# Two-layer trunk: attention, gated convolution, SGU, pooling branches and MLP

A Trainium2 kernel in Tile, and a series of changes to it. Each change is traced through the code, then its result is given.

The kernel runs two layers over 640 columns of activations held as eight 128-partition tiles, and most fp32 matmul operands are split into a high and a low F32R part. SP streams weight slabs into the `raw` tag, `split` turns them into `wh` and `wl` tiles, and PE consumes them in the fixed sequence `ORDER`. PE and SP issue in program order under `manual_schedule`, while the other engines are ordered by data dependencies and priority. Inside `_weave`, the generator `fill` (convolution inputs and gates) alternates on PE with `attention`. Every tag of a pool has a fixed number of slots, and once all are taken a new tile waits until an older tile of its tag has had its last access.

## The inputs

The reference program's inputs, by name, type and shape:

~~~text
x_prompt: float32 [1, 128, 1024]
x_sample: float32 [1, 512, 1024]
cache_k: float32 [1, 2, 128, 2, 64]
cache_v: float32 [1, 2, 128, 2, 64]
c: float32 [1, 1024]
c_ctx: float32 [1024]
w_mod: float32 [2, 1024, 6144]
b_mod: float32 [2, 6144]
norm1_g: float32 [2, 1024]
w_in: float32 [2, 1024, 3328]
q_norm_g: float32 [2, 64]
k_norm_g: float32 [2, 64]
conv_w: float32 [2, 31, 512]
conv_b: float32 [2, 512]
conv_ln_g: float32 [2, 512]
conv_ln_b: float32 [2, 512]
pool_w: float32 [2, 4, 128, 128]
pool_scale: float32 [2, 512]
sgu_norm_g: float32 [2, 512]
sgu_w: float32 [2, 4, 128, 128]
sgu_b: float32 [2, 4, 128]
w_branch: float32 [2, 4, 512, 1024]
w_gate: float32 [2, 1024, 4096]
b_gate: float32 [2, 4096]
w_out: float32 [2, 1024, 1024]
norm2_g: float32 [2, 1024]
w_mlp_in: float32 [2, 1024, 4096]
w_mlp_out: float32 [2, 4096, 1024]
final_norm_g: float32 [1024]
~~~

## The kernel

This version passes the check below.

~~~python
from contextlib import ExitStack, contextmanager
import numpy as np
import concourse.bass as bass
import concourse.tile as tile
from concourse import mybir
from concourse._compat import with_exitstack
F32 = mybir.dt.float32
F32R = mybir.dt.float32r
AF = mybir.ActivationFunctionType
ALU = mybir.AluOpType
AX = mybir.AxisListType
P = 128
D = 1024
KC = D // P
DEPTH = 2
SEQ = 128
LAT = 512
T = SEQ + LAT
TH = T // 2
PAST = 128
NH, NKV, HD = 8, 2, 64
HE = HD // 2
CONV_W, CONV_K = 512, 31
PADC = CONV_K // 2
CB = PADC + SEQ + PADC + LAT + PADC
CO = SEQ + PADC + LAT
NG = 4
WINDOWS = (2, 4, 8, 16)
PP = 8
PB = PP + SEQ + PP + LAT + PP
DFF = 4096
EPS = 1e-6
GRID_W = 64
CONV_LATER = 6000
DMA_AHEAD = 4
FILL = 1.4
TCARGS = dict(schedule_with_timeline_sim=True)
SEGS = ((0, SEQ, 1), (SEQ, T, 0))
HALVES = ((0, TH), (TH, T))
P0 = 512 - TH
BR_ORDER = (0, 3, 2, 1)
def _order():
    r = [("q", i) for i in range(4)] + [("k", 0), ("v", 0)] + [("a", i) for i in range(8)]
    gate = lambda b: [("g", b, m) for m in range(8)]
    branch = lambda b: [("b", b, m) for m in range(4)]
    r += gate(0) + [("sv", i) for i in range(4)] + branch(0) + [("u", i) for i in range(4)]
    r += gate(3) + [("p", i) for i in range(4)] + branch(3)
    r += gate(2) + branch(2) + gate(1) + branch(1)
    r += [("o", m) for m in range(8)] + [("i", 0, j) for j in range(8)]
    for b in range(4):
        if b < 3:
            r += [("i", b + 1, j) for j in range(8)]
        r += [("f", b, m) for m in range(8)]
    return r
ORDER = _order()
NS = len(ORDER)
C_BMOD, C_N1, C_N2, C_BG = 0, 48, 56, 64
C_CW, C_CB, C_LG, C_LB, C_PS = 96, 220, 224, 228, 232
C_QE, C_QO, C_KG, C_KS, C_FG = 236, 237, 238, 239, 240
NC = 248
def _f(x):
    return x.bitcast(F32)
def _run(g):
    try:
        while True:
            next(g)
    except StopIteration as e:
        return e.value
def _weave(main, other, ratio):
    live, due = [main, other], 0.0
    while live:
        due += ratio
        while main in live and (due >= 1 or other not in live):
            due -= 1
            if next(main, StopIteration) is StopIteration:
                live.remove(main)
        if other in live and next(other, StopIteration) is StopIteration:
            live.remove(other)
@with_exitstack
def trunk(ctx, tc, a, o):
    nc = tc.nc
    vec, act, pool, pe, sp = nc.vector, nc.scalar, nc.gpsimd, nc.tensor, nc.sync
    uid = [0]
    def nm(s):
        uid[0] += 1
        return f"{s}{uid[0]}"
    def opened(name):
        return tc.tile_pool(name=name, bufs=1, reuse_waits="tile")
    cst = ctx.enter_context(tc.tile_pool(name="cst", bufs=1))
    wp = ctx.enter_context(tc.tile_pool(name="wp", bufs=1))
    hp = ctx.enter_context(tc.tile_pool(name="hp", bufs=1))
    sm = ctx.enter_context(tc.tile_pool(name="sm", bufs=1))
    ctx.enter_context(tc.manual_schedule(engines={mybir.EngineType.PE, mybir.EngineType.SP}))
    def maker(p, tag, bufs, width):
        def mk(n=width, dt=F32, base=tag):
            return p.tile([P, n], dt, tag=tag, bufs=bufs, padded_shape=[P, width], name=nm(base))
        return mk
    hslot = maker(hp, "h", 16, T)
    gx = maker(hp, "gx", 8, T)
    tmp = maker(hp, "tmp", 6, CB)
    acc = []
    @contextmanager
    def banks(**bufs):
        with tc.tile_pool(name=nm("acc"), bufs=1, space=bass.MemoryType.PSUM, reuse_waits="tile") as p:
            acc.append((p, bufs))
            yield
            acc.pop()
    def psum(tag):
        p, bufs = acc[-1]
        return p.tile([P, 512 if tag in ("pt", "po") else 1024], F32, tag=tag, bufs=bufs[tag], name=nm(tag))
    def small(n, dt=F32, bufs=16):
        return sm.tile([P, n], dt, tag=f"sm{n}", bufs=bufs, name=nm("sm"))
    def const(n, name, dt=F32):
        return cst.tile([P, n], dt, tag=name, name=name)
    @contextmanager
    def later(n):
        save = tc.cur_priority
        tc.cur_priority = save + n
        yield
        tc.cur_priority = save
    ident, ones_d, ones_c, ones_q, ones_k = (const(P, n) for n in ("ident", "ones_d", "ones_c", "ones_q", "ones_k"))
    pfix = const(NG * 32, "pfix")
    epsc = const(4, "epsc")
    cvec = const(2 * KC, "cvec")
    silu = const(KC * 32, "silu")
    modc = [const(96, f"mod{l}") for l in range(DEPTH)]
    lcol = [const(NC, f"cols{l}") for l in range(DEPTH)]
    bgh = const(32, "bgh")
    cw = const(4 * CONV_K, "cw")
    sp.dma_start(out=cvec, in_=a["cvec"])
    x = [gx(base="x") for _ in range(KC)]
    for c in range(KC):
        pool.dma_start(out=x[c], in_=a["x"][c])
    for l in range(DEPTH):
        pool.dma_start(out=lcol[l], in_=a["cols"][l])
    for t, n in ((ident, "ident"), (ones_q, "ones_q"), (ones_k, "ones_k"), (pfix, "pfix")):
        pool.dma_start(out=t, in_=a[n])
    for n, e in enumerate((EPS, HD * EPS)):
        vec.memset(epsc[:, n:n + 1], e)
    eps1, eps_q = (epsc[:, n:n + 1] for n in range(2))
    vec.memset(ones_d, 1.0 / D)
    vec.memset(ones_c, 1.0 / CONV_W)
    vec.memset(silu, 0.0)
    sv3 = silu.rearrange("p (k m) -> p k m", m=32)
    th, t2 = small(2 * KC), small(2 * KC)
    act.activation(th, cvec, AF.Tanh, scale=0.5)
    vec.scalar_tensor_tensor(t2, th, 1.0, cvec, ALU.add, ALU.mult)
    vec.tensor_scalar(sv3[:, :, 0:2], t2.rearrange("p (k s) -> p k s", s=2), 0.5, None, ALU.mult)
    qd = [tc.dram_tile([NH, 4, HE, T], F32, name=f"qd{l}") for l in range(DEPTH)]
    kd = [tc.dram_tile([2, P, T], F32, name=f"kd{l}") for l in range(DEPTH)]
    xd = tc.dram_tile([KC, P, T], F32, name="xd")
    order = [(l, s) for l in range(DEPTH) for s in range(NS)]
    nxt = {"dma": 0, "split": 0, "use": 0}
    raws, ready = {}, {}
    split_on = [vec]
    def raw_tile():
        return wp.tile([P, 1024], F32, tag="raw", bufs=3, name=nm("raw"))
    def split(src, mk, n, eng=None, mkl=None):
        h, lo = mk(n, F32R, "h"), (mkl or mk)(n, F32R, "l")
        act.activation(h, src, AF.Copy)
        (eng or vec).tensor_tensor(lo, src, _f(h), ALU.subtract)
        return h, lo
    wh_, wl_ = maker(wp, "wh", 3, 1024), maker(wp, "wl", 3, 1024)
    def advance(i):
        last = len(order) - 1
        while nxt["dma"] <= min(i + DMA_AHEAD, last):
            l, s = order[nxt["dma"]]
            r = raw_tile()
            sp.dma_start(out=r, in_=a["slabs"][l, s])
            raws[nxt["dma"]] = r
            nxt["dma"] += 1
        while nxt["split"] <= min(i + 2, last):
            n = nxt["split"]
            ready[n] = split(raws.pop(n), wh_, 1024, split_on[0], wl_)
            nxt["split"] += 1
    def use(*key):
        i = nxt["use"]
        assert ORDER[order[i][1]] == key, (key, ORDER[order[i][1]])
        nxt["use"] += 1
        advance(i)
        return tuple(w.rearrange("p (k c) -> p k c", c=P) for w in ready.pop(i))
    def step(v, w, kk, xk, first, last):
        (wh, wl), (xh, xl) = w, xk
        for pi, (w_, x_) in enumerate(((wh, xh), (wh, xl), (wl, xh))):
            for c0, c1 in HALVES:
                pe.matmul(v[:, c0:c1], w_[:, kk, :], x_[:, c0:c1], start=first and pi == 0, stop=last and pi == 2)
    def mtile(w, acts, k0=0):
        v = psum("ps")[:, P0:P0 + T]
        for k, xk in enumerate(acts):
            step(v, w, k0 + k, xk, k == 0, k == len(acts) - 1)
            yield
        return v
    def mtiles(keys, acts):
        vs = [psum(t)[:, P0:P0 + T] for t in ("ps", "ps", "sc")]
        ws = [use(*key) for key in keys]
        for k, xk in enumerate(acts):
            for v, w in zip(vs, ws):
                step(v, w, k, xk, k == 0, k == len(acts) - 1)
            yield
        return vs
    def mm3(dst, w, xk, first, last):
        (wh, wl), (xh, xl) = w, xk
        pe.matmul(dst, wh, xh, start=first, stop=False)
        pe.matmul(dst, wh, xl, start=False, stop=False)
        pe.matmul(dst, wl, xh, start=False, stop=last)
    def rstd_from(v, n, eps_t, eps, mk):
        r, u = mk(n, F32, "r"), mk(n, F32, "u")
        act.activation(r, v, AF.Abs_reciprocal_sqrt, bias=eps_t)
        vec.scalar_tensor_tensor(u, r, -0.5, r, ALU.mult, ALU.mult)
        vec.scalar_tensor_tensor(u, v, eps, u, ALU.add, ALU.mult)
        vec.scalar_tensor_tensor(r, u, 1.5, r, ALU.add, ALU.mult)
        return r
    def colsum(ones, src, n=T):
        hn = (n + 1) // 2
        v = psum("sc")[:, 512 - hn:512 - hn + n]
        for c0, c1 in ((0, hn), (hn, n)):
            pe.matmul(v[:, c0:c1], ones, src[:, c0:c1], start=True, stop=True)
        return v
    def sumsq(acc, xk, n, mk):
        q = mk(n, F32, "sq")
        act.activation(q, xk, AF.Square)
        if acc is None:
            return q
        vec.tensor_tensor(acc, acc, q, ALU.add)
        return acc
    def mod3(l, v):
        return modc[l].rearrange("p (v c s) -> p v c s", v=6, s=2)[:, v]
    def mod_steps(l, g):
        loads = [(k, j) for k in range(KC) for j in range(2)]
        got = {}
        def fetch(n):
            if n < len(loads):
                k, j = loads[n]
                got[n] = raw_tile()
                sp.dma_start(out=got[n], in_=a["w_mod"][l, k * P:(k + 1) * P, (2 * g + j) * D:(2 * g + j + 1) * D])
        fetch(0)
        yield
        t = psum("pt")
        for n, (k, j) in enumerate(loads):
            fetch(n + 1)
            r = got.pop(n)
            for hh in range(2):
                q = 2 * j + hh
                pe.matmul(t[32 * q:32 * q + 32], sv3[:, k, :], r[:, hh * 512:(hh + 1) * 512], start=k == 0, stop=k == KC - 1)
            yield
        rows = tmp(512)
        act.activation(rows, t, AF.Copy)
        yield
        tr = psum("pt")
        for nb in range(4):
            pe.transpose(tr[:, nb * P:(nb + 1) * P], rows[:, nb * P:(nb + 1) * P], ident)
        tv = tr.rearrange("p (n q m) -> p q n m", q=4, m=32)
        bm = lcol[l][:, C_BMOD:C_BMOD + 48].rearrange("p (v c) -> p v c", v=6)
        for q in range(4):
            v, c0 = 2 * g + q // 2, (q % 2) * 4
            vec.tensor_tensor(mod3(l, v)[:, c0:c0 + 4, :], tv[:, q, :, 0:2],
                              bm[:, v, c0:c0 + 4, None].to_broadcast([P, 4, 2]), ALU.add)
        yield
    side = []
    def tick():
        while side:
            if next(side[0], StopIteration) is not StopIteration:
                return
            side.pop(0)
    def flush():
        while side:
            tick()
    def scale_of(l, v, cg):
        s3 = small(2 * KC).rearrange("p (c s) -> p c s", s=2)
        vec.scalar_tensor_tensor(s3, mod3(l, v), 1.0, lcol[l][:, cg:cg + KC, None].to_broadcast([P, KC, 2]), ALU.add, ALU.mult)
        return s3
    def normed(ss, av, bv):
        r = rstd_from(colsum(ones_d, ss), T, eps1, EPS, tmp)
        out = []
        for c in range(KC):
            h0 = tmp(T)
            h, lo = hslot(T, F32R), hslot(T, F32R)
            for c0, c1, s in SEGS:
                vec.scalar_tensor_tensor(h0[:, c0:c1], x[c][:, c0:c1], av[:, c, s:s + 1], r[:, c0:c1], ALU.mult, ALU.mult)
            for c0, c1, s in SEGS:
                act.activation(h[:, c0:c1], h0[:, c0:c1], AF.Identity, bias=bv[:, c, s:s + 1])
            for c0, c1, s in SEGS:
                vec.scalar_tensor_tensor(lo[:, c0:c1], h0[:, c0:c1], bv[:, c, s:s + 1], _f(h)[:, c0:c1], ALU.add, ALU.subtract)
            out.append((h, lo))
        return out
    def qk(l, h, ap):
        lc = lcol[l]
        pt_ = maker(ap, "p", 6, T)
        rC, rS = gx(), gx()
        pool.dma_start(out=rC, in_=a["rope"][0])
        pool.dma_start(out=rS, in_=a["rope"][1])
        pr, sq = {}, {}
        def take_q(i, v):
            grp, e = divmod(i, 2)
            pr[i] = tmp(T)
            act.activation(pr[i], v, AF.Copy, scale=lc[:, (C_QE, C_QO)[e]:(C_QE, C_QO)[e] + 1])
            sq[grp] = sumsq(sq.get(grp), v, T, pt_)
        def rope_q(grp):
            r = rstd_from(colsum(ones_q, sq[grp]), T, eps_q, HD * EPS, pt_)
            cr, sr = gx(), gx()
            vec.tensor_tensor(cr, rC, r, ALU.mult)
            vec.tensor_tensor(sr, rS, r, ALU.mult)
            for e in range(2):
                m1, m2 = gx(), gx()
                vec.tensor_tensor(m1, pr[2 * grp], (cr, sr)[e], ALU.mult)
                vec.tensor_tensor(m2, pr[2 * grp + 1], (sr, cr)[e], ALU.mult)
                vec.tensor_tensor(m1, m1, m2, (ALU.subtract, ALU.add)[e])
                for part, y in enumerate(split(m1, pt_, T)):
                    pool.dma_start(out=qd[l][4 * grp:4 * grp + 4, 2 * part + e], in_=_f(y))
        for i, v in enumerate((yield from mtiles([("q", 0), ("q", 1), ("q", 2)], h))):
            take_q(i, v)
        v = yield from mtile(use("q", 3), h)
        take_q(3, v)
        rope_q(0)
        v = yield from mtile(use("k", 0), h)
        kp, kq = tmp(T), tmp(T)
        ss = sumsq(None, v, T, pt_)
        act.activation(kp, v, AF.Copy)
        rope_q(1)
        v = yield from mtile(use("v", 0), h)
        r = rstd_from(colsum(ones_k, ss), T, eps1, EPS, pt_)
        vec.tensor_tensor(kp, kp, r, ALU.mult)
        for b in range(2):
            pool.dma_start(out=kq[64 * b:64 * b + 64], in_=kp[64 - 64 * b:128 - 64 * b])
        vec.scalar_tensor_tensor(kp, kp, lc[:, C_KG:C_KG + 1], rC, ALU.mult, ALU.mult)
        pool.dma_start(out=o["nk"][l], in_=kp[:, 0:SEQ])
        vec.scalar_tensor_tensor(kq, kq, lc[:, C_KS:C_KS + 1], rS, ALU.mult, ALU.mult)
        vec.tensor_tensor(kp[0:64], kp[0:64], kq[0:64], ALU.subtract)
        vec.tensor_tensor(kp[64:128], kp[64:128], kq[64:128], ALU.add)
        for part, y in enumerate(split(kp, pt_, T)):
            pool.dma_start(out=kd[l][part], in_=_f(y))
        ks = [[ap.tile([P, T + PAST], F32R, tag="kk", bufs=4, name=nm("kk")) for _ in range(2)] for _ in range(NKV)]
        for kv in range(NKV):
            ck = tmp(PAST)
            pool.dma_start(out=ck, in_=a["ck"][l, kv])
            act.activation(ks[kv][0][:, T:], ck, AF.Copy)
            vec.tensor_tensor(ks[kv][1][:, T:], ck, _f(ks[kv][0])[:, T:], ALU.subtract)
            for part in range(2):
                src = kd[l][part].rearrange("(e v i) t -> v e i t", e=2, v=2)[kv]
                for rep in range(2):
                    pool.dma_start(out=_f(ks[kv][part])[64 * rep:64 * rep + 64, 0:T], in_=src)
        vf = tmp(T)
        act.activation(vf, v, AF.Copy)
        pool.dma_start(out=o["nv"][l], in_=vf[:, 0:SEQ])
        vt = ap.tile([P, 6 * 256], F32R, tag="vt", bufs=1, name=nm("vt"))
        v5, f5 = (z.rearrange("p (b v q d) -> p b v q d", b=6, v=2, q=2) for z in (vt, _f(vt)))
        cv = tmp(P)
        pool.dma_start(out=cv, in_=a["cv"][l])
        c3 = cv.rearrange("p (v d) -> p v d", v=2)
        for kv in range(NKV):
            act.activation(v5[:, 5, kv, 0, :], c3[:, kv, :], AF.Copy)
            vec.tensor_tensor(v5[:, 5, kv, 1, :], c3[:, kv, :], f5[:, 5, kv, 0, :], ALU.subtract)
        def v_rows():
            pt = psum("sc")
            for b in range(5):
                pe.transpose(pt[:, b * P:(b + 1) * P], vf[:, b * P:(b + 1) * P], ident)
            pv = pt[:, 0:T].rearrange("p (b v d) -> p b v d", b=5, v=2)
            for kv in range(NKV):
                act.activation(v5[:, 0:5, kv, 0, :], pv[:, :, kv, :], AF.Copy)
                vec.tensor_tensor(v5[:, 0:5, kv, 1, :], pv[:, :, kv, :], f5[:, 0:5, kv, 0, :], ALU.subtract)
        return ks, vt.rearrange("p (b v m) -> p b v m", b=6, v=2), v_rows
    def attention(l, ks, vt, ap, bo):
        pt_ = maker(ap, "p", 6, T)
        hmk, lmk = maker(ap, "pth", 3, 512), maker(ap, "ptl", 3, 512)
        qt_ = maker(ap, "q", 2, T)
        parts = {}
        def scores(hd, q):
            kh, kl = ks[hd // 4]
            out = parts.setdefault(hd, [])
            for qt in range(4):
                v = psum("sc")[:, P0:P0 + T]
                lq = q[:, SEQ + qt * P:SEQ + (qt + 1) * P]
                for pi, kk in enumerate((kh, kl)):
                    for c0, c1 in HALVES:
                        pe.matmul(v[:, c0:c1], lq, kk[:, SEQ + c0:SEQ + c1], start=pi == 0, stop=pi == 1)
                nmax, s_, p_ = small(1), small(1), pt_()
                vec.tensor_reduce(nmax, v, axis=AX.X, op=ALU.max, negate=True)
                act.activation(p_, v, AF.Exp, bias=nmax, accum_out=s_)
                vec.reciprocal(s_, s_)
                vec.tensor_scalar(p_, p_, s_, None, ALU.mult)
                out.append(p_)
                yield
        def values(hd, ps_):
            pp = []
            po = None
            for j in range(6):
                if j < 5:
                    pt = psum("pt")
                    for qt in range(4):
                        pe.transpose(pt[:, qt * P:(qt + 1) * P], ps_[qt][:, j * P:(j + 1) * P], ident)
                    pp.append(split(pt, hmk, 512, None, lmk))
                if j > 0:
                    if po is None:
                        po = psum("po")
                    for pi in range(2):
                        pe.matmul(po, vt[:, j, hd // 4, :], pp[j - 1][pi], start=j == 1 and pi == 0, stop=j == 5 and pi == 1)
                yield
            merge(po, 0, T - SEQ, hd, SEQ)
        def merge(po, b0, n, hd, c0):
            hf = slice(64 * (hd % 2), 64 * (hd % 2) + 64)
            t = tmp(512)
            act.activation(t[0:64, 0:n], po[64:128, b0:b0 + n], AF.Copy)
            s_ = tmp(512)
            vec.tensor_tensor(s_[hf, 0:n], po[0:64, b0:b0 + n], t[0:64, 0:n], ALU.add)
            bh, bl = bo[hd // 2]
            act.activation(bh[hf, c0:c0 + n], s_[hf, 0:n], AF.Copy)
            last[0] = vec.tensor_tensor(bl[hf, c0:c0 + n], s_[hf, 0:n], _f(bh)[hf, c0:c0 + n], ALU.subtract).ins
        def context(kv):
            kh, kl = ks[kv]
            q = qt_(512, F32R)
            pool.dma_start(out=_f(q).rearrange("p (h t) -> p h t", h=4),
                           in_=qd[l][4 * kv:4 * kv + 4].rearrange("h e i t -> (e i) h t")[:, :, 0:SEQ])
            v = psum("sc")[:, 0:512]
            for i in range(4):
                for pi, kk in enumerate((kh, kl)):
                    pe.matmul(v[:, i * P:(i + 1) * P], q[:, i * P:(i + 1) * P], kk[:, 0:SEQ], start=pi == 0, stop=pi == 1)
            yield
            v3 = v.rearrange("p (h t) -> p h t", h=4)
            nmax, s_, p_ = small(4), small(4), pt_(512)
            vec.tensor_reduce(nmax, v3, axis=AX.X, op=ALU.max, negate=True)
            for i in range(4):
                act.activation(p_[:, i * P:(i + 1) * P], v[:, i * P:(i + 1) * P], AF.Exp, bias=nmax[:, i:i + 1], accum_out=s_[:, i:i + 1])
            vec.reciprocal(s_, s_)
            p3 = p_.rearrange("p (h t) -> p h t", h=4)
            vec.tensor_tensor(p3, p3, s_[:, :, None].to_broadcast([P, 4, P]), ALU.mult)
            yield
            yield
            pt = psum("pt")
            for i in range(4):
                pe.transpose(pt[:, i * P:(i + 1) * P], p_[:, i * P:(i + 1) * P], ident)
            pp = split(pt, hmk, 512, None, lmk)
            yield
            yield
            po = psum("po")
            for pi in range(2):
                pe.matmul(po, vt[:, 0, kv, :], pp[pi], start=pi == 0, stop=pi == 1)
            for i in range(4):
                merge(po, i * P, P, 4 * kv + i, 0)
            yield
        def fetch(hd):
            q = qt_(T, F32R)
            pool.dma_start(out=_f(q), in_=qd[l][hd])
            return q
        def steps(g, n):
            for _ in range(n):
                try:
                    next(g)
                except StopIteration as e:
                    return e.value
                yield
        q = fetch(0)
        cur = scores(0, q)
        yield from steps(cur, 4)
        for hd in range(NH):
            done = parts[hd]
            if hd + 1 < NH:
                q = fetch(hd + 1)
                cur = scores(hd + 1, q)
                yield from steps(cur, 2)
            yield from values(hd, done)
            if hd + 1 < NH:
                yield from steps(cur, 2)
        yield from context(0)
        yield from context(1)
    def conv_in(l, c, h, cv):
        g = yield from mtile(use("a", 2 * c), h)
        t = tmp(T)
        act.activation(t, g, AF.Tanh, scale=0.5)
        v = yield from mtile(use("a", 2 * c + 1), h)
        b = cv(CB)
        for p0, p1 in ((0, PADC), (PADC + SEQ, 2 * PADC + SEQ), (CB - PADC, CB)):
            pool.memset(b[:, p0:p1], 0.0)
        for c0, c1, b0 in ((0, SEQ, PADC), (SEQ, T, 2 * PADC + SEQ)):
            vec.scalar_tensor_tensor(b[:, b0:b0 + c1 - c0], t[:, c0:c1], 1.0, v[:, c0:c1], ALU.add, ALU.mult)
        return b
    def conv_taps(l, c, b, cv):
        y = cv(CO)
        vec.tensor_scalar(y, b[:, 0:CO], cw[:, c * CONV_K:c * CONV_K + 1], lcol[l][:, C_CB + c:C_CB + c + 1], ALU.mult, ALU.add)
        for j in range(1, CONV_K):
            vec.scalar_tensor_tensor(y, b[:, j:j + CO], cw[:, c * CONV_K + j:c * CONV_K + j + 1], y, ALU.mult, ALU.add)
        return y
    def conv_out(l, ys, bo, mk):
        lc = lcol[l]
        s = mk(CO)
        vec.tensor_tensor(s, ys[0], ys[1], ALU.add)
        for y in ys[2:]:
            vec.tensor_tensor(s, s, y, ALU.add)
        yield
        m = colsum(ones_c, s, CO)
        ss = None
        for y in ys:
            vec.tensor_tensor(y, y, m, ALU.subtract)
            ss = sumsq(ss, y, CO, mk)
        yield
        r = rstd_from(colsum(ones_c, ss, CO), CO, eps1, EPS, mk)
        hg = small(2 * NG)
        vec.tensor_scalar(hg, lc[:, C_LG:C_LG + 2 * NG], 0.5, None, ALU.mult)
        for c, y in enumerate(ys):
            vec.tensor_tensor(y, y, r, ALU.mult)
            t = mk(CO)
            act.activation(t, y, AF.Tanh, scale=hg[:, c:c + 1], bias=hg[:, NG + c:NG + c + 1])
            vec.tensor_scalar(y, y, hg[:, c:c + 1], hg[:, NG + c:NG + c + 1], ALU.mult, ALU.add)
            z = mk(T)
            for c0, c1, b0 in ((0, SEQ, 0), (SEQ, T, SEQ + PADC)):
                n = c1 - c0
                vec.scalar_tensor_tensor(z[:, c0:c1], t[:, b0:b0 + n], 1.0, y[:, b0:b0 + n], ALU.add, ALU.mult)
            bo.append(split(z, bslot[0], T))
    def gelu2(v, n):
        q, t = tmp(n), tmp(n)
        act.activation(q, v, AF.Square)
        vec.tensor_scalar(q, q, 0.044715, 1.0, ALU.mult, ALU.add)
        vec.tensor_tensor(q, q, v, ALU.mult)
        act.activation(t, q, AF.Tanh, scale=float(np.sqrt(2.0 / np.pi)))
        vec.scalar_tensor_tensor(q, t, 1.0, v, ALU.add, ALU.mult)
        return q
    def sgu_v(l, h, mk):
        ac = [psum(t) for t in ("sc", "pt", "po", "ps")]
        dst = [ac[0][:, 0:512], ac[0][:, 512:1024], ac[1], ac[2], ac[3][:, 0:512]]
        gr, sb, wr = mk(512), mk(512), mk(512)
        for t, n in ((gr, "sgu_g"), (wr, "sgu_w"), (sb, "sgu_b")):
            pool.dma_start(out=t, in_=a[n][l])
        sw = split(wr, mk, 512)
        for s in range(4):
            wh, wl = (w.rearrange("p k c -> p (k c)") for w in use("sv", s))
            for b in range(5):
                for kk in range(2):
                    k = 2 * s + kk
                    hh, hl = (z[:, b * P:(b + 1) * P] for z in h[k])
                    ws = slice(kk * 512, (kk + 1) * 512)
                    for pi, (x_, w_) in enumerate(((hh, wh), (hh, wl), (hl, wh))):
                        pe.matmul(dst[b], x_, w_[:, ws], start=k == 0 and pi == 0, stop=k == KC - 1 and pi == 2)
                yield
        vs, s_ = [], small(5)
        for b in range(5):
            q = gelu2(dst[b], 512)
            g, t = mk(512), tmp(512)
            vec.tensor_copy(g, q)
            act.activation(t, q, AF.Square, accum_out=s_[:, b:b + 1])
            vs.append(g)
        vec.tensor_scalar(s_, s_, 1.0 / CONV_W, 4 * EPS, ALU.mult, ALU.add)
        r, u = small(5), small(5)
        act.activation(r, s_, AF.Abs_reciprocal_sqrt)
        vec.scalar_tensor_tensor(u, r, -0.5, r, ALU.mult, ALU.mult)
        vec.tensor_tensor(u, u, s_, ALU.mult)
        vec.scalar_tensor_tensor(r, u, 1.5, r, ALU.add, ALU.mult)
        vn = []
        for b in range(5):
            vec.scalar_tensor_tensor(vs[b], vs[b], r[:, b:b + 1], gr, ALU.mult, ALU.mult)
            vn.append(split(vs[b], mk, 512))
        return vn, sw, sb
    def sgu_out(g, vn, sw, sb, h):
        v = yield from mtile(use("u", g), h)
        us = gelu2(v, T)
        t = psum("sc")
        cs = slice(g * P, (g + 1) * P)
        for b in range(5):
            mm3(t[:, b * P:(b + 1) * P], tuple(z[:, cs] for z in vn[b]), tuple(z[:, cs] for z in sw), True, True)
        y = tmp(T)
        y3, t3 = (z.rearrange("p (b i) -> p b i", i=P) for z in (y, t[:, 0:T]))
        vec.tensor_tensor(y3, t3, sb[:, None, cs].to_broadcast([P, 5, P]), ALU.add)
        vec.scalar_tensor_tensor(y, y, 0.5, us, ALU.mult, ALU.mult)
        return split(y, bslot[0], T)
    def pool_in(g, h, mk):
        v = yield from mtile(use("p", g), h)
        b = tmp(PB)
        for p0, p1 in ((0, PP), (PP + SEQ, 2 * PP + SEQ), (PB - PP, PB)):
            pool.memset(b[:, p0:p1], 0.0)
        parts = ((0, SEQ, PP), (SEQ, T, 2 * PP + SEQ))
        for c0, c1, b0 in parts:
            act.activation(b[:, b0:b0 + c1 - c0], v[:, c0:c1], AF.Copy)
        w = WINDOWS[g]
        cur, n, st = b, PB, 1
        bufs = [tmp(PB), tmp(PB)]
        while st < w:
            n -= st
            nx = bufs[0]
            pool.tensor_tensor(nx[:, 0:n], cur[:, 0:n], cur[:, st:st + n], ALU.add)
            cur, st = nx, 2 * st
            bufs.reverse()
        off = PP - w // 2
        fx = pfix[:, g * 32:(g + 1) * 32]
        for f0, b0 in ((0, 0), (8, SEQ - 8), (16, SEQ + PP), (24, SEQ + PP + LAT - 8)):
            pool.tensor_tensor(cur[:, off + b0:off + b0 + 8], cur[:, off + b0:off + b0 + 8], fx[:, f0:f0 + 8], ALU.mult)
        z = tmp(T)
        for c0, c1, b0 in parts:
            o0 = b0 - PP + off
            vec.scalar_tensor_tensor(z[:, c0:c1], cur[:, o0:o0 + c1 - c0], 1.0 / w, b[:, b0:b0 + c1 - c0], ALU.mult, ALU.subtract)
        return split(z, mk, T)
    def pool_out(l, zs, pw):
        out = []
        for g in range(NG):
            v = yield from mtile([w.rearrange("p (g d) -> p g d", g=NG) for w in pw], [zs[g]], k0=g)
            h, lo = bslot[0](T, F32R), bslot[0](T, F32R)
            sc = lcol[l][:, C_PS + g:C_PS + g + 1]
            act.activation(h, v, AF.Copy, scale=sc)
            vec.scalar_tensor_tensor(lo, v, sc, _f(h), ALU.mult, ALU.subtract)
            out.append((h, lo))
        return out
    def gate(bi, m, h, gs):
        v = yield from mtile(use("g", bi, m), h)
        g = gx()
        act.activation(g, v, AF.Tanh, scale=0.5, bias=bgh[:, bi * 8 + m:bi * 8 + m + 1])
        gs.append(g)
    def branch(bi, gs, br, merged, mg):
        for mp in range(4):
            w = use("b", bi, mp)
            for m in (2 * mp, 2 * mp + 1):
                v = yield from mtile(w, br, k0=4 * (m % 2))
                if merged[m] is None:
                    merged[m] = mg()
                    vec.scalar_tensor_tensor(merged[m], gs[m], 1.0, v, ALU.add, ALU.mult)
                else:
                    vec.scalar_tensor_tensor(gs[m], gs[m], 1.0, v, ALU.add, ALU.mult)
                    pool.tensor_tensor(merged[m], merged[m], gs[m], ALU.add)
                tick()
    def gates(bi, h):
        gs = []
        for m in range(KC):
            _run(gate(bi, m, h, gs))
            tick()
        return gs
    def residual(xc, v, gv, c):
        for c0, c1, s in SEGS:
            vec.scalar_tensor_tensor(xc[:, c0:c1], v[:, c0:c1], gv[:, c, s:s + 1], xc[:, c0:c1], ALU.mult, ALU.add)
    bslot, last = [None], [None]
    ss = None
    for c in range(KC):
        ss = sumsq(ss, x[c], T, tmp)
    main = ExitStack()
    main.enter_context(banks(ps=2, sc=1, pt=1, po=1))
    side.append(mod_steps(0, 0))
    flush()
    for l in range(DEPTH):
        lc = lcol[l]
        h = normed(ss, scale_of(l, 1, C_N1), mod3(l, 0))
        vec.tensor_scalar(bgh, lc[:, C_BG:C_BG + 32], 0.5, None, ALU.mult)
        vec.tensor_scalar(cw, lc[:, C_CW:C_CW + 4 * CONV_K], 0.5, None, ALU.mult)
        split_on[0] = pool
        with opened(f"mx{l}") as mx:
            bslot[0] = maker(mx, "bo", 8, T)
            cv = maker(mx, "cv", 5, CB)
            merged, gs, ys = [None] * KC, [], []
            with opened(f"at{l}") as ap:
                ks, vt, v_rows = _run(qk(l, h, ap))
                for c in range(2):
                    ys.append(_run(conv_in(l, c, h, cv)))
                v_rows()
                at = [(bslot[0](T, F32R), bslot[0](T, F32R)) for _ in range(4)]
                def fill():
                    for c in range(2, 4):
                        ys.append((yield from conv_in(l, c, h, cv)))
                    for m in range(KC):
                        yield from gate(0, m, h, gs)
                main.close()
                with banks(ps=1, sc=1, pt=3, po=1):
                    _weave(fill(), attention(l, ks, vt, ap, at), FILL)
                main.enter_context(banks(ps=2, sc=1, pt=1, po=1))
            with later(CONV_LATER), tc.issue_after(last[0]):
                ys = [conv_taps(l, c, b, cv) for c, b in enumerate(ys)]
            with opened(f"mg{l}") as mgp:
                mg = maker(mgp, "mg", 8, T)
                with opened(f"sg{l}") as gp:
                    mk = maker(gp, "v", 15, 512)
                    vn, sw, sb = _run(sgu_v(l, h, mk))
                    _run(branch(0, gs, at, merged, mg))
                    sg = [_run(sgu_out(g, vn, sw, sb, h)) for g in range(NG)]
                side.extend([mod_steps(l, 1), mod_steps(l, 2)])
                gs = gates(3, h)
                with opened(f"pl{l}") as gp:
                    mk = maker(gp, "z", 8, T)
                    zs = [_run(pool_in(g, h, mk)) for g in range(NG)]
                    wmk = maker(gp, "pw", 3, 512)
                    wr = wmk(512)
                    pool.dma_start(out=wr, in_=a["pool_w"][l])
                    pw = split(wr, wmk, 512)
                    _run(branch(3, gs, sg, merged, mg))
                    gs = gates(2, h)
                    po = _run(pool_out(l, zs, pw))
                    _run(branch(2, gs, po, merged, mg))
                with opened(f"co{l}") as gp:
                    co = []
                    steps = conv_out(l, ys, co, maker(gp, "c", 8, CO))
                    next(steps)
                    gs = []
                    for m in range(KC):
                        _run(gate(1, m, h, gs))
                        tick()
                        if m in (0, 2):
                            next(steps, None)
                    _run(branch(1, gs, co, merged, mg))
                flush()
                g1 = small(2 * KC).rearrange("p (c s) -> p c s", s=2)
                vec.tensor_scalar(g1, mod3(l, 2), 0.5, None, ALU.mult)
                x = [gx(base="x") for _ in range(KC)]
                for c in range(KC):
                    pool.dma_start(out=x[c], in_=(a["x"] if l == 0 else xd)[c])
                mh = [split(m, hslot, T) for m in merged]
        split_on[0] = vec
        ss = None
        for m in range(KC):
            residual(x[m], _run(mtile(use("o", m), mh)), g1, m)
            ss = sumsq(ss, x[m], T, tmp)
        h = normed(ss, scale_of(l, 4, C_N2), mod3(l, 3))
        with opened(f"ml{l}") as mp:
            fslot = maker(mp, "f", 32, T)
            def relu2(v):
                r = tmp(T)
                act.activation(r, v, AF.Relu)
                vec.tensor_tensor(r, r, r, ALU.mult)
                return split(r, fslot, T)
            def mlp_in(b):
                out = []
                if b == 0:
                    out += [relu2(v) for v in _run(mtiles([("i", 0, j) for j in range(3)], h))]
                for j in range(len(out), 8):
                    out.append(relu2(_run(mtile(use("i", b, j), h))))
                return out
            f = mlp_in(0)
            if l + 1 < DEPTH:
                side.append(mod_steps(l + 1, 0))
            ss = None
            for b in range(4):
                fn = mlp_in(b + 1) if b < 3 else None
                for m in range(KC):
                    residual(x[m], _run(mtile(use("f", b, m), f)), mod3(l, 5), m)
                    tick()
                    if b == 3:
                        ss = sumsq(ss, x[m], T, tmp)
                        if l + 1 < DEPTH:
                            pool.dma_start(out=xd[m], in_=x[m])
                f = fn
        flush()
    r = rstd_from(colsum(ones_d, ss), T, eps1, EPS, tmp)
    main.close()
    for c in range(KC):
        y = tmp(T)
        vec.scalar_tensor_tensor(y, x[c], lcol[0][:, C_FG + c:C_FG + c + 1], r, ALU.mult, ALU.mult)
        sp.dma_start(out=o["y"][c], in_=y)
def _kslab(w):
    k = w.shape[0] // P
    return w.reshape(k, P, w.shape[1]).transpose(1, 0, 2).reshape(P, -1)
def _slab(key, w):
    kind, i2 = key[0], 2 * np.arange(HE)
    o1 = NH * HD
    o2 = o1 + P
    o3 = o2 + P
    o4 = o3 + 2 * CONV_W
    o5 = o4 + 512
    if kind == "g":
        c = key[1] * D + key[2] * P
        return _kslab(w["w_gate"][:, c:c + P])
    if kind == "b":
        return np.concatenate([_kslab(w["w_branch"][key[1]][:, m * P:(m + 1) * P]) for m in (2 * key[2], 2 * key[2] + 1)], axis=1)
    if kind == "o":
        return _kslab(w["w_out"][:, key[1] * P:(key[1] + 1) * P])
    if kind == "i":
        c = key[1] * 1024 + key[2] * P
        return _kslab(w["w_mlp_in"][:, c:c + P])
    if kind == "f":
        return _kslab(w["w_mlp_out"][key[1] * 1024:(key[1] + 1) * 1024, key[2] * P:(key[2] + 1) * P])
    n = key[1]
    if kind == "sv":
        return _kslab(w["w_in"][2 * n * P:(2 * n + 2) * P, o5 + 512:o5 + 1024])
    cols = {
        "q": lambda: np.concatenate([h * HD + i2 + n % 2 for h in range(4 * (n // 2), 4 * (n // 2) + 4)]),
        "k": lambda: np.concatenate([o1 + kv * HD + i2 + e for e in range(2) for kv in range(2)]),
        "v": lambda: np.arange(o2, o3),
        "a": lambda: o3 + (CONV_W if n % 2 == 0 else 0) + (n // 2) * P + np.arange(P),
        "p": lambda: o4 + n * P + np.arange(P),
        "u": lambda: o5 + n * P + np.arange(P),
    }[kind]()
    return _kslab(w["w_in"][:, cols])
def _slabs(w):
    return np.stack([_slab(k, w) for k in ORDER])
def _col(v):
    return np.asarray(v).reshape(-1, P).T
def _cols(l, i):
    t = np.zeros((P, NC), np.float32)
    t[:, C_BMOD:C_BMOD + 48] = _col(i["b_mod"][l])
    t[:, C_N1:C_N1 + 8] = _col(i["norm1_g"][l])
    t[:, C_N2:C_N2 + 8] = _col(i["norm2_g"][l])
    t[:, C_BG:C_BG + 32] = _col(i["b_gate"][l])
    t[:, C_CW:C_CW + 124] = i["conv_w"][l].reshape(CONV_K, 4, P).transpose(2, 1, 0).reshape(P, -1)
    t[:, C_CB:C_CB + 4] = _col(i["conv_b"][l])
    t[:, C_LG:C_LG + 4] = _col(i["conv_ln_g"][l])
    t[:, C_LB:C_LB + 4] = _col(i["conv_ln_b"][l])
    t[:, C_PS:C_PS + 4] = _col(i["pool_scale"][l])
    qg, kg = i["q_norm_g"][l], i["k_norm_g"][l]
    t[:, C_QE] = np.tile(qg[0::2], 4)
    t[:, C_QO] = np.tile(qg[1::2], 4)
    t[:, C_KG] = np.concatenate([kg[0::2]] * 2 + [kg[1::2]] * 2)
    t[:, C_KS] = np.concatenate([kg[1::2]] * 2 + [kg[0::2]] * 2)
    t[:, C_FG:C_FG + 8] = _col(i["final_norm_g"])
    return t
def _shape_constants():
    n = np.arange(LAT)
    inv = np.float32(10000.0) ** (-np.arange(0, HE, 2, dtype=np.float32) / np.float32(HE))
    ang = np.concatenate([(n // GRID_W).astype(np.float32)[:, None] * inv,
                          (n % GRID_W).astype(np.float32)[:, None] * inv], axis=1)
    rope = np.zeros((2, P, T), np.float32)
    rope[0, :, :SEQ] = 1.0
    rope[0, :, SEQ:] = np.tile(np.cos(ang).T, (4, 1))
    rope[1, :, SEQ:] = np.tile(np.sin(ang).T, (4, 1))
    fix = np.ones((P, NG, 32), np.float32)
    for g, w in enumerate(WINDOWS):
        for f0, n_, t0 in ((0, SEQ, 0), (8, SEQ, SEQ - 8), (16, LAT, 0), (24, LAT, LAT - 8)):
            t = np.arange(t0, t0 + 8)
            cnt = np.clip(t - w // 2 + w, 0, n_) - np.clip(t - w // 2, 0, n_)
            fix[:, g, f0:f0 + 8] = (w / cnt).astype(np.float32)
    p = np.arange(P)
    oq = (p[:, None] // 32 == p[None] // 32).astype(np.float32)
    ok = ((p[:, None] // 32) % 2 == (p[None] // 32) % 2).astype(np.float32) / HD
    return {"rope": rope, "pfix": fix.reshape(P, -1), "ones_q": oq, "ones_k": ok, "ident": np.eye(P, dtype=np.float32)}
def _arrays(i):
    x = np.concatenate([i["x_prompt"][0].T, i["x_sample"][0].T], axis=1)
    r = {"x": x.reshape(KC, P, T)}
    r["cvec"] = np.stack([_col(i["c"][0]), _col(i["c_ctx"])], axis=2).reshape(P, -1)
    r["w_mod"] = i["w_mod"]
    ws = ("w_in", "w_gate", "w_branch", "w_out", "w_mlp_in", "w_mlp_out")
    r["slabs"] = np.stack([_slabs({k: i[k][l] for k in ws}) for l in range(DEPTH)])
    r["cols"] = np.stack([_cols(l, i) for l in range(DEPTH)])
    ck = i["cache_k"][0].transpose(0, 2, 3, 1).reshape(DEPTH, NKV, HE, 2, PAST).transpose(0, 1, 3, 2, 4)
    r["ck"] = np.concatenate([ck, ck], axis=2).reshape(DEPTH, NKV, P, PAST)
    r["cv"] = i["cache_v"][0].reshape(DEPTH, PAST, P)
    r["sgu_g"] = np.repeat(i["sgu_norm_g"][:, None, :], P, axis=1)
    r["sgu_w"] = i["sgu_w"].transpose(0, 3, 1, 2).reshape(DEPTH, P, 512)
    r["sgu_b"] = np.repeat(i["sgu_b"].reshape(DEPTH, 1, 512), P, axis=1)
    r["pool_w"] = i["pool_w"].transpose(0, 2, 1, 3).reshape(DEPTH, P, 512)
    r.update(_shape_constants())
    return {k: np.ascontiguousarray(v) for k, v in r.items()}
_OUTS = {"y": (KC, P, T), "nk": (DEPTH, P, SEQ), "nv": (DEPTH, P, SEQ)}
def kernel(**inputs):
    import concourse.bacc as _bacc
    from concourse.bass_utils import run_bass_kernel_spmd as _run
    arrays = {f"in_{k}": v for k, v in _arrays({k: np.asarray(v) for k, v in inputs.items()}).items()}
    nc = _bacc.Bacc("TRN2", target_bir_lowering=False, num_devices=1)
    a = {k[3:]: nc.dram_tensor(k, v.shape, mybir.dt.from_np(v.dtype), kind="ExternalInput").ap() for k, v in arrays.items()}
    o = {k: nc.dram_tensor(f"out_{k}", s, F32, kind="ExternalOutput").ap() for k, s in _OUTS.items()}
    with tile.TileContext(nc, **TCARGS) as tc:
        trunk(tc, a, o)
    r = _run(nc, [arrays], core_ids=[0]).results[0]
    y = r["out_y"].reshape(D, T).T
    nk = r["out_nk"].reshape(DEPTH, 2, NKV, HE, SEQ).transpose(0, 4, 2, 3, 1).reshape(1, DEPTH, SEQ, NKV, HD)
    nv = r["out_nv"].reshape(DEPTH, NKV, HD, SEQ).transpose(0, 3, 1, 2)[None]
    return y[None, :SEQ], y[None, SEQ:], nk, nv
~~~

## The check

Each version is built for the chip and then run in the instruction-level simulator with its race detector on. The run must end, and the outputs must be finite and agree with the reference within bounds. A version can fail by a data race (a PSUM bank conflict among them), a semaphore race, a deadlock, NaN or inf, wrong values, a read of memory that it has not written, or a refusal by the build. The simulator fills memory that was never written with NaN and refuses most reads of bytes that still belong to an earlier tile. Tile gives a tile its slot at its first write; tiles of one tag take their slots in the order in which the code first writes them, while other ready work may be reordered; a deadlock over slots is found when the kernel is built.

## Change 1, to the kernel above

~~~diff
--- before.py
+++ after.py
@@ -404,7 +404,7 @@
             vec.tensor_tensor(s_[hf, 0:n], po[0:64, b0:b0 + n], t[0:64, 0:n], ALU.add)
             bh, bl = bo[hd // 2]
             act.activation(bh[hf, c0:c0 + n], s_[hf, 0:n], AF.Copy)
-            last[0] = vec.tensor_tensor(bl[hf, c0:c0 + n], s_[hf, 0:n], _f(bh)[hf, c0:c0 + n], ALU.subtract).ins
+            vec.tensor_tensor(bl[hf, c0:c0 + n], s_[hf, 0:n], _f(bh)[hf, c0:c0 + n], ALU.subtract)
         def context(kv):
             kh, kl = ks[kv]
             q = qt_(512, F32R)
@@ -622,7 +622,7 @@
     def residual(xc, v, gv, c):
         for c0, c1, s in SEGS:
             vec.scalar_tensor_tensor(xc[:, c0:c1], v[:, c0:c1], gv[:, c, s:s + 1], xc[:, c0:c1], ALU.mult, ALU.add)
-    bslot, last = [None], [None]
+    bslot = [None]
     ss = None
     for c in range(KC):
         ss = sumsq(ss, x[c], T, tmp)
@@ -655,7 +655,7 @@
                 with banks(ps=1, sc=1, pt=3, po=1):
                     _weave(fill(), attention(l, ks, vt, ap, at), FILL)
                 main.enter_context(banks(ps=2, sc=1, pt=1, po=1))
-            with later(CONV_LATER), tc.issue_after(last[0]):
+            with later(CONV_LATER):
                 ys = [conv_taps(l, c, b, cv) for c, b in enumerate(ys)]
             with opened(f"mg{l}") as mgp:
                 mg = maker(mgp, "mg", 8, T)
~~~

The change drops `tc.issue_after(last[0])` and the `last` record, leaving `later(CONV_LATER)` alone to place the `conv_taps` instructions. Two things are to be checked: whether each access to `b`, `y` and `cw` in `conv_taps` is ordered by its own data dependencies, and whether the five `cv` slots can serve the four `b` tiles and then the `y` tiles wherever the taps are scheduled.

`conv_taps` opens each `y` with one `vec.tensor_scalar` and follows with 30 `vec.scalar_tensor_tensor` calls that read and rewrite `y`, so the 31 instructions form a chain. Each also reads `b`, written by `pool.memset` and two vector instructions in `conv_in`, and `cw`, written at the head of the layer and overwritten in layer 1. The Trainium skill's page "VectorE: DVE Perf Modes" says that a same-engine read-after-write needs a semaphore. The tracked accesses to `y`, `b` and `cw` supply those waits; `issue_after` added issue order only.

First writes in tag `cv` follow the code: four `b` tiles, then four `y` tiles. The `b` tiles and the first `y` fill the five slots. The first `b` is read only by the first chain, so its end frees a slot for the second `y`; the second and third `b` serve the third and fourth `y` the same way. Every wait points at an earlier chain, and no chain needs a matmul that PE issues after `conv_in`. The slots serve all eight tiles wherever the taps land.

Verdict: it passes the check.

Result: the version passed the check.

## Change 2, to the kernel above

~~~diff
--- before.py
+++ after.py
@@ -33,7 +33,7 @@
 GRID_W = 64
 CONV_LATER = 6000
 DMA_AHEAD = 4
-FILL = 1.4
+FILL = 0.7
 TCARGS = dict(schedule_with_timeline_sim=True)
 SEGS = ((0, SEQ, 1), (SEQ, T, 0))
 HALVES = ((0, TH), (TH, T))
@@ -285,7 +285,7 @@
         return out
     def qk(l, h, ap):
         lc = lcol[l]
-        pt_ = maker(ap, "p", 6, T)
+        pt_ = maker(ap, "p", 8, T)
         rC, rS = gx(), gx()
         pool.dma_start(out=rC, in_=a["rope"][0])
         pool.dma_start(out=rS, in_=a["rope"][1])
@@ -360,42 +360,35 @@
                 vec.tensor_tensor(v5[:, 0:5, kv, 1, :], pv[:, :, kv, :], f5[:, 0:5, kv, 0, :], ALU.subtract)
         return ks, vt.rearrange("p (b v m) -> p b v m", b=6, v=2), v_rows
     def attention(l, ks, vt, ap, bo):
-        pt_ = maker(ap, "p", 6, T)
-        hmk, lmk = maker(ap, "pth", 3, 512), maker(ap, "ptl", 3, 512)
-        qt_ = maker(ap, "q", 2, T)
-        parts = {}
-        def scores(hd, q):
-            kh, kl = ks[hd // 4]
-            out = parts.setdefault(hd, [])
+        pt_ = maker(ap, "p", 8, T)
+        hmk, lmk = maker(ap, "pth", 2, 512), maker(ap, "ptl", 2, 512)
+        qt_ = maker(ap, "q", 2, 512)
+        parts, halves = {}, {}
+        def scores(hd, qt, q):
+            v = psum("sc")[:, P0:P0 + T]
+            lq = q[:, qt * P:(qt + 1) * P]
+            for pi, kk in enumerate(ks[hd // 4]):
+                for c0, c1 in HALVES:
+                    pe.matmul(v[:, c0:c1], lq, kk[:, SEQ + c0:SEQ + c1], start=pi == 0, stop=pi == 1)
+            nmax, s_, p_ = small(1), small(1), pt_()
+            vec.tensor_reduce(nmax, v, axis=AX.X, op=ALU.max, negate=True)
+            act.activation(p_, v, AF.Exp, bias=nmax, accum_out=s_)
+            vec.reciprocal(s_, s_)
+            vec.tensor_scalar(p_, p_, s_, None, ALU.mult)
+            parts[hd, qt] = p_
+        def turn(hd, j):
+            pt = psum("pt")
             for qt in range(4):
-                v = psum("sc")[:, P0:P0 + T]
-                lq = q[:, SEQ + qt * P:SEQ + (qt + 1) * P]
-                for pi, kk in enumerate((kh, kl)):
-                    for c0, c1 in HALVES:
-                        pe.matmul(v[:, c0:c1], lq, kk[:, SEQ + c0:SEQ + c1], start=pi == 0, stop=pi == 1)
-                nmax, s_, p_ = small(1), small(1), pt_()
-                vec.tensor_reduce(nmax, v, axis=AX.X, op=ALU.max, negate=True)
-                act.activation(p_, v, AF.Exp, bias=nmax, accum_out=s_)
-                vec.reciprocal(s_, s_)
-                vec.tensor_scalar(p_, p_, s_, None, ALU.mult)
-                out.append(p_)
-                yield
-        def values(hd, ps_):
-            pp = []
-            po = None
-            for j in range(6):
-                if j < 5:
-                    pt = psum("pt")
-                    for qt in range(4):
-                        pe.transpose(pt[:, qt * P:(qt + 1) * P], ps_[qt][:, j * P:(j + 1) * P], ident)
-                    pp.append(split(pt, hmk, 512, None, lmk))
-                if j > 0:
-                    if po is None:
-                        po = psum("po")
-                    for pi in range(2):
-                        pe.matmul(po, vt[:, j, hd // 4, :], pp[j - 1][pi], start=j == 1 and pi == 0, stop=j == 5 and pi == 1)
-                yield
-            merge(po, 0, T - SEQ, hd, SEQ)
+                pe.transpose(pt[:, qt * P:(qt + 1) * P], parts[hd, qt][:, j * P:(j + 1) * P], ident)
+            halves[hd, j] = split(pt, hmk, 512, None, lmk)
+        def values(hd, j):
+            if j == 0:
+                parts["po"] = psum("po")
+            po = parts["po"]
+            for pi in range(2):
+                pe.matmul(po, vt[:, 1 + j, hd // 4, :], halves[hd, j][pi], start=j == 0 and pi == 0, stop=j == 4 and pi == 1)
+            if j == 4:
+                merge(po, 0, T - SEQ, hd, SEQ)
         def merge(po, b0, n, hd, c0):
             hf = slice(64 * (hd % 2), 64 * (hd % 2) + 64)
             t = tmp(512)
@@ -416,14 +409,13 @@
                     pe.matmul(v[:, i * P:(i + 1) * P], q[:, i * P:(i + 1) * P], kk[:, 0:SEQ], start=pi == 0, stop=pi == 1)
             yield
             v3 = v.rearrange("p (h t) -> p h t", h=4)
-            nmax, s_, p_ = small(4), small(4), pt_(512)
+            nmax, s_, p_ = small(4), small(4), tmp(512)
             vec.tensor_reduce(nmax, v3, axis=AX.X, op=ALU.max, negate=True)
             for i in range(4):
                 act.activation(p_[:, i * P:(i + 1) * P], v[:, i * P:(i + 1) * P], AF.Exp, bias=nmax[:, i:i + 1], accum_out=s_[:, i:i + 1])
             vec.reciprocal(s_, s_)
             p3 = p_.rearrange("p (h t) -> p h t", h=4)
             vec.tensor_tensor(p3, p3, s_[:, :, None].to_broadcast([P, 4, P]), ALU.mult)
-            yield
             yield
             pt = psum("pt")
             for i in range(4):
@@ -438,30 +430,29 @@
                 merge(po, i * P, P, 4 * kv + i, 0)
             yield
         def fetch(hd):
-            q = qt_(T, F32R)
-            pool.dma_start(out=_f(q), in_=qd[l][hd])
+            q = qt_(512, F32R)
+            pool.dma_start(out=_f(q), in_=qd[l].rearrange("h e i t -> h (e i) t")[hd, :, SEQ:T])
             return q
-        def steps(g, n):
-            for _ in range(n):
-                try:
-                    next(g)
-                except StopIteration as e:
-                    return e.value
+        side_units = {4: context(0), 6: context(1)}
+        q = fetch(0)
+        for hd in range(NH + 1):
+            nq = fetch(hd + 1) if hd + 1 < NH else None
+            for u in ("S0", "T0", "S1", "T1", "V0", "S2", "T2", "V1", "S3", "T3", "V2", "T4", "V3", "V4"):
+                i = int(u[1])
+                if u[0] == "S" and hd < NH:
+                    scores(hd, i, q)
+                elif u[0] == "T" and hd:
+                    turn(hd - 1, i)
+                elif u[0] == "V" and hd:
+                    values(hd - 1, i)
+                else:
+                    continue
                 yield
-        q = fetch(0)
-        cur = scores(0, q)
-        yield from steps(cur, 4)
-        for hd in range(NH):
-            done = parts[hd]
-            if hd + 1 < NH:
-                q = fetch(hd + 1)
-                cur = scores(hd + 1, q)
-                yield from steps(cur, 2)
-            yield from values(hd, done)
-            if hd + 1 < NH:
-                yield from steps(cur, 2)
-        yield from context(0)
-        yield from context(1)
+                if hd in side_units and i % 2 == 0:
+                    if next(side_units[hd], StopIteration) is StopIteration:
+                        del side_units[hd]
+                    yield
+            q = nq
     def conv_in(l, c, h, cv):
         g = yield from mtile(use("a", 2 * c), h)
         t = tmp(T)
~~~

The change splits attention into `scores`, `turn` and `values` units in a fixed order, runs `context` inside heads 4 and 6, and resizes several tags. Two things are to be checked: whether `context`'s tile in the two-slot `q` tag gets its slot before PE reaches its matmuls, and whether the single `po` slot is released before `context`'s matmul on `po` comes up in PE order.

`qt_` has two slots. In the pass `hd` = 4, head 4's `q`, fetched one pass earlier, holds one, and `fetch(hd + 1)` has given the other to head 5. Unit `S0` issues `scores(4, 0, q)`; as `i % 2 == 0`, `context(0)` then starts, asks for a third `q` tile and issues its eight score matmuls.

PE issues in program order, so those matmuls stand ahead of `S1`, `S2` and `S3`. They wait for the DMA into the third tile, the DMA waits for a slot, head 4's slot is freed only after `S3`, and head 5's only in the next pass. PE is stopped before `S1`, so the circle is closed. The weight matmuls of `fill` queue behind it, and the `wh` and `raw` slots stay occupied.

The one `po` slot holds a second circle. `V0` takes it for head 3 until `V4`, and `context` advances after `S0`, `T0`, `V0`, `S2` and `T2`; the fifth advance issues its `po` matmul ahead of `V1`. PE never gets that far, because the `q` circle stops it first.

Verdict: it deadlocks.

Result: the version deadlocked.

~~~text
DeadlockException: Deadlock detected!
Tile q334_1722 (needed by I-1723, InstDMACopy from kernel.py::404) is waiting for a slot of tag 'q' of pool 'at0' (bufs=2); all of that tag's slots are held by q284_1514, q324_1689.
Tile h371_1879 (needed by I-1881, InstActivation from kernel.py::160) is waiting for a slot of tag 'wh' of pool 'wp' (bufs=3); all of that tag's slots are held by h266_1414, h298_1559, h331_1711.
Tile raw402_2022 (needed by I-2023, InstDMACopy from kernel.py::169) is waiting for a slot of tag 'raw' of pool 'wp' (bufs=3); all of that tag's slots are held by raw297_1557, raw330_1709, raw370_1877.
If the tiles on a line above must be live at the same time, raise bufs= for their tag or give some of them another tag.
  line 830, in kernel: with tile.TileContext(nc, **TCARGS) as tc:
~~~

## Change 3, on top of change 1

~~~diff
--- before.py
+++ after.py
@@ -33,7 +33,6 @@
 GRID_W = 64
 CONV_LATER = 6000
 DMA_AHEAD = 4
-FILL = 1.4
 TCARGS = dict(schedule_with_timeline_sim=True)
 SEGS = ((0, SEQ, 1), (SEQ, T, 0))
 HALVES = ((0, TH), (TH, T))
@@ -90,6 +89,7 @@
     wp = ctx.enter_context(tc.tile_pool(name="wp", bufs=1))
     hp = ctx.enter_context(tc.tile_pool(name="hp", bufs=1))
     sm = ctx.enter_context(tc.tile_pool(name="sm", bufs=1))
+    psp = ctx.enter_context(tc.tile_pool(name="psp", bufs=1, space=bass.MemoryType.PSUM))
     ctx.enter_context(tc.manual_schedule(engines={mybir.EngineType.PE, mybir.EngineType.SP}))
     def maker(p, tag, bufs, width):
         def mk(n=width, dt=F32, base=tag):
@@ -98,16 +98,9 @@
     hslot = maker(hp, "h", 16, T)
     gx = maker(hp, "gx", 8, T)
     tmp = maker(hp, "tmp", 6, CB)
-    acc = []
-    @contextmanager
-    def banks(**bufs):
-        with tc.tile_pool(name=nm("acc"), bufs=1, space=bass.MemoryType.PSUM, reuse_waits="tile") as p:
-            acc.append((p, bufs))
-            yield
-            acc.pop()
+    PSUM_BUFS = {"ps": 2, "sc": 1, "pt": 1, "po": 1}
     def psum(tag):
-        p, bufs = acc[-1]
-        return p.tile([P, 512 if tag in ("pt", "po") else 1024], F32, tag=tag, bufs=bufs[tag], name=nm(tag))
+        return psp.tile([P, 512 if tag[0] == "p" and tag != "ps" else 1024], F32, tag=tag, bufs=PSUM_BUFS[tag], name=nm(tag))
     def small(n, dt=F32, bufs=16):
         return sm.tile([P, n], dt, tag=f"sm{n}", bufs=bufs, name=nm("sm"))
     def const(n, name, dt=F32):
@@ -472,12 +465,11 @@
             pool.memset(b[:, p0:p1], 0.0)
         for c0, c1, b0 in ((0, SEQ, PADC), (SEQ, T, 2 * PADC + SEQ)):
             vec.scalar_tensor_tensor(b[:, b0:b0 + c1 - c0], t[:, c0:c1], 1.0, v[:, c0:c1], ALU.add, ALU.mult)
-        return b
-    def conv_taps(l, c, b, cv):
         y = cv(CO)
-        vec.tensor_scalar(y, b[:, 0:CO], cw[:, c * CONV_K:c * CONV_K + 1], lcol[l][:, C_CB + c:C_CB + c + 1], ALU.mult, ALU.add)
-        for j in range(1, CONV_K):
-            vec.scalar_tensor_tensor(y, b[:, j:j + CO], cw[:, c * CONV_K + j:c * CONV_K + j + 1], y, ALU.mult, ALU.add)
+        with later(CONV_LATER):
+            vec.tensor_scalar(y, b[:, 0:CO], cw[:, c * CONV_K:c * CONV_K + 1], lcol[l][:, C_CB + c:C_CB + c + 1], ALU.mult, ALU.add)
+            for j in range(1, CONV_K):
+                vec.scalar_tensor_tensor(y, b[:, j:j + CO], cw[:, c * CONV_K + j:c * CONV_K + j + 1], y, ALU.mult, ALU.add)
         return y
     def conv_out(l, ys, bo, mk):
         lc = lcol[l]
@@ -514,8 +506,8 @@
         vec.scalar_tensor_tensor(q, t, 1.0, v, ALU.add, ALU.mult)
         return q
     def sgu_v(l, h, mk):
-        ac = [psum(t) for t in ("sc", "pt", "po", "ps")]
-        dst = [ac[0][:, 0:512], ac[0][:, 512:1024], ac[1], ac[2], ac[3][:, 0:512]]
+        acc = [psum(t) for t in ("sc", "pt", "po", "ps")]
+        dst = [acc[0][:, 0:512], acc[0][:, 512:1024], acc[1], acc[2], acc[3][:, 0:512]]
         gr, sb, wr = mk(512), mk(512), mk(512)
         for t, n in ((gr, "sgu_g"), (wr, "sgu_w"), (sb, "sgu_b")):
             pool.dma_start(out=t, in_=a[n][l])
@@ -626,8 +618,6 @@
     ss = None
     for c in range(KC):
         ss = sumsq(ss, x[c], T, tmp)
-    main = ExitStack()
-    main.enter_context(banks(ps=2, sc=1, pt=1, po=1))
     side.append(mod_steps(0, 0))
     flush()
     for l in range(DEPTH):
@@ -651,12 +641,7 @@
                         ys.append((yield from conv_in(l, c, h, cv)))
                     for m in range(KC):
                         yield from gate(0, m, h, gs)
-                main.close()
-                with banks(ps=1, sc=1, pt=3, po=1):
-                    _weave(fill(), attention(l, ks, vt, ap, at), FILL)
-                main.enter_context(banks(ps=2, sc=1, pt=1, po=1))
-            with later(CONV_LATER):
-                ys = [conv_taps(l, c, b, cv) for c, b in enumerate(ys)]
+                _weave(fill(), attention(l, ks, vt, ap, at), 1.2)
             with opened(f"mg{l}") as mgp:
                 mg = maker(mgp, "mg", 8, T)
                 with opened(f"sg{l}") as gp:
@@ -731,7 +716,6 @@
                 f = fn
         flush()
     r = rstd_from(colsum(ones_d, ss), T, eps1, EPS, tmp)
-    main.close()
     for c in range(KC):
         y = tmp(T)
         vec.scalar_tensor_tensor(y, x[c], lcol[0][:, C_FG + c:C_FG + c + 1], r, ALU.mult, ALU.mult)
~~~

The change replaces the reopened PSUM pools with one fixed pool, so attention has one `pt` slot and two `ps`, and moves the conv taps into `conv_in` under `later`. Two things are to be checked: whether each `pt` tile can be released before PE needs the next one, and whether five `cv` slots suffice when `b` and `y` are first written alternately.

`PSUM_BUFS` asks for two `ps` and one `sc` of two banks each and one bank each for `pt` and `po`, the eight banks that the Trainium skill's page "PSUM — Partial Sum Buffer" gives. In step `j` of `values` four transposes fill `pt`, and `split` reads it twice, by a ScalarE copy and a VectorE subtraction. Those two need a slot in `pth` and `ptl`, which have three each. The slot they reuse belongs to the half three back, whose `po` matmuls PE issued before these transposes. `context` reads its `pt` only in its own `split`, after all heads' `po` matmuls. No release needs a later PE instruction.

In tag `cv` the order of first writes is `b0`, `y0`, `b1`, `y1`, `b2`, `y2`, `b3`, `y3`, numbered by channel. Five fit at once. `y2` takes the slot of `b0` after the 31 taps of channel 0, `b3` that of `b1` after channel 1, and `y3` that of `b2` after channel 2. Each chain reads only its own `b` and `y`, `cw` and `lcol`, so lower priority delays it but cannot close a circle.

Verdict: it passes the check.

Result: the version passed the check.

## Change 4, to the kernel above

~~~diff
--- before.py
+++ after.py
@@ -414,9 +414,8 @@
             for i in range(4):
                 for pi, kk in enumerate((kh, kl)):
                     pe.matmul(v[:, i * P:(i + 1) * P], q[:, i * P:(i + 1) * P], kk[:, 0:SEQ], start=pi == 0, stop=pi == 1)
-            yield
             v3 = v.rearrange("p (h t) -> p h t", h=4)
-            nmax, s_, p_ = small(4), small(4), pt_(512)
+            nmax, s_, p_ = small(4), small(4), tmp(512)
             vec.tensor_reduce(nmax, v3, axis=AX.X, op=ALU.max, negate=True)
             for i in range(4):
                 act.activation(p_[:, i * P:(i + 1) * P], v[:, i * P:(i + 1) * P], AF.Exp, bias=nmax[:, i:i + 1], accum_out=s_[:, i:i + 1])
~~~

The change removes the yield between `context`'s score matmuls and its softmax, and takes `p_` from `tmp` instead of `pt_`. Two things are to be checked: whether the six `tmp` slots can hold `p_` until its transposes alongside the tiles that `fill` and `merge` take, and whether the single `sc` slot is released by the softmax before PE needs it again.

`attention` yields 4 + 7 × 10 + 6 = 80 times before `context(0)` begins. `fill` yields 4 × 8 + 8 × 8 = 96 times, and at `FILL = 1.4` its 97th call, which ends it, comes in round 70, so all its code, including both `t = tmp(T)` tiles of `conv_in`, precedes `context`. Each `merge` takes two `tmp` tiles, released by ScalarE and VectorE instructions alone. Between the request for `p_` and its four transposes no other `tmp` tile is requested; the four merges of `context` come after them. `p_` therefore gets one of six slots without waiting on later PE work, and its 512 columns fit the 685 of the tag.

The score tile `v` holds the one `sc` slot. Its readers are `tensor_reduce` and four Exp activations, which need `p_` and two width-4 tiles from sixteen slots. PE's next matmul into `sc` is in `context(1)`, behind the transposes of `p_`, and nothing the softmax waits for stands behind it. With `fill` exhausted, the removed yield leaves PE's order as it was.

Verdict: it passes the check.

Result: the version passed the check.

## Change 5, to the kernel above

~~~diff
--- before.py
+++ after.py
@@ -108,7 +108,8 @@
     def psum(tag):
         p, bufs = acc[-1]
         return p.tile([P, 512 if tag in ("pt", "po") else 1024], F32, tag=tag, bufs=bufs[tag], name=nm(tag))
-    def small(n, dt=F32, bufs=16):
+    def small(n, dt=F32):
+        bufs = 16 if n == 1 else 6
         return sm.tile([P, n], dt, tag=f"sm{n}", bufs=bufs, name=nm("sm"))
     def const(n, name, dt=F32):
         return cst.tile([P, n], dt, tag=name, name=name)
~~~

The change removes the `bufs` parameter of `small` and gives widths other than one six slots instead of sixteen. Two things are to be checked: whether the first width-16 tiles are read for the last time before a seventh and an eighth must be written, and whether the width-4 tiles of `context` and width-5 tiles of `sgu_v` fit six slots.

The tag is `f"sm{n}"`, so each width has its own slots, and no caller passes `bufs`. Width 16 is requested eight times, in the order `th`, `t2`, `scale_of(0, 1, ...)`, `g1`, `scale_of(0, 4, ...)`, `scale_of(1, 1, ...)`, `g1`, `scale_of(1, 4, ...)`. The seventh waits for one of the first six to be free: `th` was last read by the instruction that writes `t2`. The eighth can follow `t2`, last read by the instruction that fills `sv3`. Both reads precede the matmuls of the first `mod_steps`, so the slots are long free.

Width 4 has two tiles per `context` and two contexts per layer, eight in all. The seventh and eighth, in layer 1, reuse the `nmax` and `s_` of layer 0's first context, whose last readers are Exp and the broadcast multiplication in that context. Width 5 has `s_`, `r` and `u` once per layer, exactly six, with no reuse. Width 8 has one `hg` per layer. Width 1 keeps sixteen slots, so every request is served.

Verdict: it passes the check.

Result: the version passed the check.
